# A change to a kernel

A Trainium2 kernel in Tile. Each change is traced through the code before it is run; then its result is given, and at the end why.

## The inputs

From the reference program:

~~~python
D_MODEL = 1024
BATCH = 1
SEQ = 256
DEPTH = 1
PLE_DIM = 256
MLA_HEADS = 8
QK_NOPE_DIM = 64
QK_ROPE_DIM = 32
V_HEAD_DIM = 64
Q_LORA_RANK = 384
KV_LORA_RANK = 256
ROPE_THETA = 10000.0
Q_BLOCK = 128
CONV_CHANNELS = 512
CONV_WIDTH = 31
MLA_WIDTH = MLA_HEADS * V_HEAD_DIM
D_MIX = MLA_WIDTH + CONV_CHANNELS
IN_PROJ_DIM = Q_LORA_RANK + KV_LORA_RANK + QK_ROPE_DIM + 2 * CONV_CHANNELS
D_FF = 2816
FFN_CONV_WIDTH = 3
NORM_EPS = 1e-6
DEPTH_2 = 2
CHUNK = 64
N_META = 16
DIFF_HEADS = 4
DIFF_HEAD_DIM = 64
DIFF_V_DIM = 2 * DIFF_HEAD_DIM
FOX_HEADS = 8
FOX_HEAD_DIM = 64
DIFF_QK_W = DIFF_HEADS * 2 * DIFF_HEAD_DIM
DIFF_V_W = DIFF_HEADS * DIFF_V_DIM
FOX_W = FOX_HEADS * FOX_HEAD_DIM
EVEN_IN_W = 2 * DIFF_QK_W + DIFF_V_W + 3 * FOX_W + FOX_HEADS
EVEN_MIX_W = DIFF_V_W + FOX_W
RET_HEADS = 4
RET_QK_DIM = D_MODEL // RET_HEADS
RET_V_DIM = 2 * RET_QK_DIM
RET_QK_W = RET_HEADS * RET_QK_DIM
RET_V_W = RET_HEADS * RET_V_DIM
RET_IN_W = 2 * RET_QK_W + 2 * RET_V_W
def setup_inputs(seed=0):
    out = dict(first_inputs(seed))
    for name, value in second_inputs(seed + 1).items():
        if name != "x":
            out[name + "_2"] = value
    return out
def setup_inputs(seed=0):
    import zlib
    import numpy as np
    out = dict(_drawn_inputs(seed))
    spreads = {}
    factors = {'g_q_a': 4.571,
     'g_kv_a': 3.035,
     'conv_b': 3.192,
     'conv_ln_b': 17.382,
     'ffn_dw_b': 8.0,
     'g_ple': 3.215,
     'diff_lambda_2': 5.55,
     'diff_subln_g_2': 35.53,
     'conv_ln_g': 2.726}
    for name, (base, spread) in spreads.items():
        noise = np.random.default_rng([zlib.crc32(name.encode()), seed]).standard_normal(out[name].shape)
        drawn = base * np.exp(spread * noise) if base else spread * noise
        out[name] = __import__('jax').numpy.asarray(drawn.astype(out[name].dtype))
    for name, factor in factors.items():
        out[name] = (out[name] * factor).astype(out[name].dtype)
    return out
~~~

## The kernel

This version passes the check below. Parts that the changes do not touch are left out, as marked.

~~~python
import math
from contextlib import ExitStack
import numpy as np
import concourse.bass as bass
import concourse.tile as tile
from concourse import mybir
from concourse._compat import with_exitstack
F32 = mybir.dt.float32
F32R = mybir.dt.float32r
I32 = mybir.dt.int32
AF = mybir.ActivationFunctionType
ALU = mybir.AluOpType
AX = mybir.AxisListType
P = 128
T = 256
NM = 16
T2 = T + NM
TX = T2 + 2
D = 1024
KD = D // P
DFF = 2816
KF1 = DFF // P
KF2 = 4096 // P
UB = 8
NEG = -1.0e30
LOW = 1500
LG = 3
LATE0 = 2
LATE1 = 2
WOL = 3
XL_ = 4
SMB = 5
UB_U = 3
TB_T = 4
TB_E = 3
PT = 17
EVEN_ORDER = (
# ... lines 38 to 40 left out
EVEN_START = {
# ... lines 42 to 46 left out
ALPHA = 4.0 ** 0.25
MLA_SCALE = 96.0 ** -0.5
LAM_INIT = 0.8 - 0.6 * math.exp(0.0)
COLS = [
    ("g_mix_pre", 8), ("g_q_a", 3), ("g_kv_a", 2), ("conv_w", 124), ("conv_b", 4),
    ("conv_ln_g", 4), ("conv_ln_b", 4), ("dw_w", 66), ("dw_b", 22),
    ("ln_g00", 8), ("ln_g01", 8), ("ln_g10", 8), ("ln_b00", 8), ("ln_b01", 8), ("ln_b10", 8),
    ("f_bias", 1), ("inv_freq", 1), ("turn", 1), ("phase", 1), ("sign", 1),
]
OFF = {}
_o = 0
for _n, _c in COLS:
    OFF[_n] = _o
    _o += _c
NCOLS = _o
ROWS = ["g_mix_post", "g_ffn_pre", "g_ffn_post", "g_ple", "ln_g11", "ln_b11"]
class Weights:
    def __init__(self, nc, wall, raw_p, h_p, l_p, ahead=1):
        self.nc, self.wall = nc, wall
        self.raw_p, self.h_p, self.l_p = raw_p, h_p, l_p
        self.ahead = ahead
        self.n_units = wall.shape[0]
        self.loaded = 0
        self.units = {}
        self.pos = 0
    def _load(self):
        nc, u = self.nc, self.loaded
        raw = self.raw_p.tile([P, UB * P], F32, tag="wraw", name="wraw")
        h = self.h_p.tile([P, UB * P], F32R, tag="wh", name="wh")
        lo = self.l_p.tile([P, UB * P], F32R, tag="wl", name="wl")
# ... lines 77 to 86 left out
        self.loaded += 1
    def take(self, n, width=1):
        out = []
        for _ in range(n):
            u, o = divmod(self.pos, UB)
            while self.loaded <= min(u + self.ahead, self.n_units - 1):
                self._load()
            h, lo = self.units[u]
            s = slice(o * P, (o + width) * P)
            out.append((h[:, s], lo[:, s]))
            self.pos += width
            self.units.pop(u - 12, None)
        return out
@with_exitstack
def tile_kernel(ctx: ExitStack, tc: tile.TileContext, A: dict, out: bass.AP, dbg=None, stop=None):
    nc = tc.nc
    PE, ACT, DVE, POOL = nc.tensor, nc.scalar, nc.vector, nc.gpsimd
    const = ctx.enter_context(tc.tile_pool(name="const", bufs=1))
    raw_p = ctx.enter_context(tc.tile_pool(name="raw_p", bufs=4))
    h_p = ctx.enter_context(tc.tile_pool(name="h_p", bufs=5))
    l_p = ctx.enter_context(tc.tile_pool(name="l_p", bufs=5))
    slot = ctx.enter_context(tc.tile_pool(name="slot", bufs=8))
    act1 = ctx.enter_context(tc.tile_pool(name="act1", bufs=1))
    tmp = ctx.enter_context(tc.tile_pool(name="tmp", bufs=4))
    sm_p = ctx.enter_context(tc.tile_pool(name="sm_p", bufs=2))
    tiny = ctx.enter_context(tc.tile_pool(name="tiny", bufs=2))
    psA = ctx.enter_context(tc.tile_pool(name="psA", bufs=3, space=bass.MemoryType.PSUM))
    psS = ctx.enter_context(tc.tile_pool(name="psS", bufs=2, space=bass.MemoryType.PSUM))
    psT = ctx.enter_context(tc.tile_pool(name="psT", bufs=2, space=bass.MemoryType.PSUM))
    psO = ctx.enter_context(tc.tile_pool(name="psO", bufs=1, space=bass.MemoryType.PSUM))
    W = Weights(nc, A["wall"], raw_p, h_p, l_p)
    def S(name, shape=None, dt=F32):
        return slot.tile(shape or [P, 8, T2], dt, tag="S", name=name)
    def Z(name, shape=None, dt=F32):
        return act1.tile(shape or [P, 8, T2], dt, tag="Z", bufs=2, name=name)
    def acc():
        return psA.tile([P, 512], F32, tag="acc", name="acc")
    def ps_s():
        return psS.tile([P, 512], F32, tag="ps", name="ps")
    def ps_t():
        return psT.tile([P, 512], F32, tag="pt", name="pt")
    def ps_o():
        return psO.tile([P, 512], F32, tag="po", name="po")
    def tt(n=T2, tag="t", bufs=TB_T):
        bufs = TB_E if tag == "e" else bufs
        return tmp.tile([P, n], F32, tag=tag, bufs=bufs, name=tag)
    def uu(n=512):
        return tmp.tile([P, n], F32, tag="u", bufs=UB_U, name="u")
    def col(n, name, bufs=2):
        return tiny.tile([P, n], F32, tag=name, bufs=bufs, name=name)
    def sm_t():
        return sm_p.tile([P, 416], F32, tag="sm", bufs=SMB, name="sm")
    def dump(name, ap):
        if dbg is not None and name in dbg:
            nc.sync.dma_start(out=dbg[name], in_=ap)
    active = []
    def start(gen):
        active.append(gen)
    def tick():
        for g in list(active):
            if next(g, "end") == "end":
                active.remove(g)
    def drain():
        while active:
            tick()
    xT = S("xT", [P, KD, T])
    cols = const.tile([P, NCOLS], F32, name="cols")
# ... lines 154 to 156 left out
    ident = const.tile([P, P], F32, name="ident")
# ... lines 158 to 168 left out
    ones = const.tile([P, P], F32, name="ones")
    DVE.memset(ones, 1.0)
    nhalf = const.tile([P, 8], F32, name="nhalf")
    POOL.memset(nhalf, -0.5)
    def C(name, i=0, n=1):
        o = OFF[name] + i
        return cols[:, o:o + n]
    def split(x, h, lo):
        ACT.copy(h, x)
        DVE.tensor_sub(lo, x, h.bitcast(F32))
    def split_g(x, g, h, lo):
        ACT.activation(h, x, AF.Copy, scale=g)
        DVE.scalar_tensor_tensor(lo, x, g, h.bitcast(F32), op0=ALU.mult, op1=ALU.subtract)
    def mm3(o, w, x, start, stop):
        wh, wl = w
        xh, xl = x
        PE.matmul(o, lhsT=wh, rhs=xh, start=start, stop=False)
        PE.matmul(o, lhsT=wh, rhs=xl, start=False, stop=False)
        PE.matmul(o, lhsT=wl, rhs=xh, start=False, stop=stop)
    def mm3x(o, w, x, start, stop):
        wh, wl = w
        xh, xl = x
        PE.matmul(o, lhsT=xh, rhs=wh, start=start, stop=False)
        PE.matmul(o, lhsT=xh, rhs=wl, start=False, stop=False)
        PE.matmul(o, lhsT=xl, rhs=wh, start=False, stop=stop)
    def wstat(n, k, x):
        o = acc()
        for kk in range(k):
            (w,) = W.take(1)
            mm3(o[:, :n], w, x(kk), kk == 0, kk == k - 1)
        return o
    def rpow(dst, src, mul, eps):
        n = src.shape[-1]
        v = col(8, "rpow", 4)[:, :n]
        DVE.tensor_scalar(v, src, mul, eps, op0=ALU.mult, op1=ALU.add)
        POOL.tensor_tensor(dst, v, nhalf[:, :n], ALU.pow)
    def bcast(ps, c, sl, isl=slice(0, P)):
        PE.matmul(ps[:, sl], lhsT=c.to_broadcast([P, P]), rhs=ident[:, isl], start=True, stop=True)
    def bcast256(c2, ps):
        for t in range(2):
            bcast(ps, c2[:, t:t + 1], slice(t * P, (t + 1) * P))
        return ps[:, :T]
    def colsum(ps, ci, src, tiles):
        for i, t0 in enumerate(tiles):
            PE.matmul(ps[:, ci + i:ci + i + 1], lhsT=src[:, t0:t0 + P], rhs=ones[:, 0:1],
                      start=True, stop=True)
    def rows(*names):
        t = S("rows", [P, 2, D])
        for i, n in enumerate(names):
            nc.sync.dma_start(out=t[:, i, :], in_=A["rows"][ROWS.index(n)].partition_broadcast(P))
        return t[:, 0, :], t[:, 1, :]
    def xsteps(k, x, banks, ncols=2):
        for kk in range(k):
            ws = W.take(ncols, 4)
            for t in range(2):
                for c in range(ncols):
                    mm3x(banks[t][c], ws[c], x(kk, t), kk == 0, False)
            yield
    def xlast(k, n, x, banks, ncols=2):
        ws = [W.take(ncols, 4) for _ in range(n)]
        for t in range(2):
            for c in range(ncols):
                for i in range(n):
                    mm3x(banks[t][c], ws[i][c], x(k - n + i, t), k == n and i == 0, i == n - 1)
            yield t
    def token_rstd(srcs, n, eps):
        sq = col(4, "tsq")
        for c, s in enumerate(srcs):
            junk = tmp.tile([P, 512], F32, tag="junk", bufs=1, name="junk")
            ACT.activation(junk, s, AF.Square, accum_out=sq[:, c:c + 1])
        DVE.tensor_add(sq[:, 2:3], sq[:, 0:1], sq[:, 1:2])
        r = col(1, "trs")
        rpow(r, sq[:, 2:3], 1.0 / n, eps)
        return r
    def to_T(src, c, h, lo, s):
        pt = ps_t()
        for i in range(4):
            PE.transpose(pt[:, i * P:(i + 1) * P], src[:, i * P:(i + 1) * P], ident)
        split(pt.rearrange("p (a b) -> p a b", b=P), h[:, 4 * c:4 * c + 4, s], lo[:, 4 * c:4 * c + 4, s])
    low = lambda: tc.high_priority(offset=-LOW)
    XH = act1.tile([P, KD, TX], F32R, tag="XH", name="XH")
    XL = act1.tile([P, KD, TX], F32R, tag="XL", name="XL")
    W._load()
    xtok = Z("xtok", [P, 2, D])
# ... lines 253 to 256 left out
    def xb1(kk):
        return XH[:, kk, :T], XL[:, kk, :T]
    conv = S("conv", [P, 2168])
    cpad = conv[:, 0:1144].rearrange("p (a t) -> p a t", a=4)
    cv = conv[:, 1144:2168].rearrange("p (a t) -> p a t", a=4)
    POOL.memset(cpad[:, :, 0:30], 0.0)
    PADC = 30
    dg = Z("dg", [P, PT, P])
    def conv_dve(j, i0, n, first):
        a = cv[:, j, :]
        w = C("conv_w", j * 31, 31)
        for i in range(i0, i0 + n):
            if first and i == i0:
                DVE.tensor_scalar(a, cpad[:, j, i:i + T], w[:, i:i + 1], C("conv_b", j), op0=ALU.mult, op1=ALU.add)
            else:
                DVE.scalar_tensor_tensor(a, cpad[:, j, i:i + T], w[:, i:i + 1], a, op0=ALU.mult, op1=ALU.add)
            yield
    def conv_pool(j, n):
        a = cv[:, j, :]
        w = C("conv_w", j * 31, 31)
        ACT.activation(a, cpad[:, j, 0:T], AF.Identity, scale=w[:, 0:1], bias=C("conv_b", j))
        for i in range(1, n):
            p = tt(T, "e")
            ACT.activation(p, cpad[:, j, i:i + T], AF.Copy, scale=w[:, i:i + 1])
            POOL.tensor_add(a, a, p)
    def run(*gens):
        gens = list(gens)
        while gens:
            for g in list(gens):
                if next(g, "end") == "end":
                    gens.remove(g)
    ss = col(4, "ss")
    for t in range(2):
        for c in range(2):
            junk = tmp.tile([P, 512], F32, tag="junk", bufs=1, name="junk")
# ... lines 292 to 315 left out
    TWO_PI = 2.0 * math.pi
    c1 = 6.28125
    c2 = float(np.float32(round((TWO_PI - c1) * 2 ** 19) / 2 ** 19))
# ... lines 319 to 326 left out
    DVE.tensor_scalar(n1, n0, 12582912.0, None, op0=ALU.add)
    DVE.tensor_scalar(n1, n1, -12582912.0, None, op0=ALU.add)
    for cc in (c1, c2, c3):
        DVE.scalar_tensor_tensor(ang, n1, -cc, ang, op0=ALU.mult, op1=ALU.add)
    DVE.tensor_scalar(ang, ang, C("phase"), 3.1415925, op0=ALU.add, op1=ALU.min)
    DVE.tensor_scalar(ang, ang, -3.1415925, C("sign"), op0=ALU.max, op1=ALU.mult)
    ACT.activation(trig, ang, AF.Sin)
    trigF = S("trigF", [P, 2, T])
    POOL.memset(trigF, 1.0)
    ACT.copy(trigF[64:128, 0, :], trig[64:128])
    ACT.copy(trigF[0:64, 1, :], trig[0:64])
    trig1 = tt(T)
    DVE.tensor_mul(trig1, trig, rstd1)
    def latent(j, hl, gname, sq):
        pk = wstat(T, KD, xb1)
        split_g(pk[:, :T], C(gname, j), hl[:, 0, j, :], hl[:, 1, j, :])
        if j == 0:
            ACT.activation(sq, pk[:, :T], AF.Square)
        else:
            q = tt(T, "g", 2)
            ACT.activation(q, pk[:, :T], AF.Square)
            DVE.tensor_add(sq, sq, q)
    def latent_rstd(sq, n, name, scale=1.0):
        pst = ps_o()
        colsum(pst, 0, sq, (0, P))
        v = col(2, "lv")
        DVE.tensor_mul(v, pst[:, 0:2], r1sq)
        w = col(2, "lw")
        rpow(w, v, 1.0 / n, 1e-6)
        r = col(2, name)
        DVE.scalar_tensor_tensor(r, w, scale, r1, op0=ALU.mult, op1=ALU.mult)
        return r
# ... lines 359 to 369 left out
    latent(1, qH, "g_q_a", qsq)
    ACT.copy(rkv_bc, bcast256(rkv, ps_s()))
    latent(2, qH, "g_q_a", qsq)
    kT = S("kT", [P, 8, T])
    qT = S("qT", [P, 8, T])
    vt = S("vt", [P, 2, 512])
    psel = ps_s()
    PE.matmul(psel[:, :T], lhsT=sel, rhs=kr, start=True, stop=True)
    kTv = kT.rearrange("p (a b) t -> p a b t", b=2)
    ACT.copy(kTv[64:128, :, 0, :], psel[64:128, :T].unsqueeze(1).to_broadcast([64, 4, T]))
    ACT.copy(kTv[0:64, :, 1, :], psel[0:64, :T].unsqueeze(1).to_broadcast([64, 4, T]))
    for j in range(4):
# ... lines 382 to 386 left out
    for kk in range(2):
# ... lines 388 to 393 left out
    FQ = trigF
# ... lines 395 to 401 left out
    mixH = S("mixH", [P, 8, T], F32R)
    mixL = S("mixL", [P, 8, T], F32R)
    TP = (slice(0, P), slice(P, 3 * P))
    mla_o = {}
    def mla_head(h):
        sc = ps_s()
        PE.matmul(sc[:, 0:P], lhsT=qT[:, h, 0:P], rhs=kT[:, h, 0:P], start=True, stop=True)
        PE.matmul(sc[:, P:3 * P], lhsT=qT[:, h, P:T], rhs=kT[:, h, :], start=True, stop=True)
        sm = sm_t()
        st = col(8, "mst", 4)
        for i, s in enumerate(TP):
            DVE.tensor_tensor_reduce(sm[:, s], sc[:, s], cmask[:, s], 1.0, NEG, op0=ALU.add,
                                     op1=ALU.max, accum_out=st[:, i:i + 1])
        DVE.tensor_scalar(st[:, 2:4], st[:, 0:2], -1.0, None, op0=ALU.mult)
        for i, s in enumerate(TP):
            ACT.activation(sm[:, s], sm[:, s], AF.Exp, bias=st[:, 2 + i:3 + i],
                           accum_out=st[:, 4 + i:5 + i])
        DVE.reciprocal(st[:, 6:8], st[:, 4:6])
        for i, s in enumerate(TP):
            POOL.tensor_scalar(sm[:, s], sm[:, s], st[:, 6 + i:7 + i], None, op0=ALU.mult)
        yield
        yield
        pt = ps_t()
        for i in range(3):
            PE.transpose(pt[:, i * P:(i + 1) * P], sm[:, i * P:(i + 1) * P], ident)
        pts = sm_p.tile([P, 384], F32, tag="pts", bufs=3, name="pts")
        ACT.copy(pts, pt[:, :384])
        yield
        e = h % 2
        if e == 0:
            mla_o[h // 2] = ps_o()
        o = mla_o[h // 2][64 * e:64 * e + 64]
        vs = slice(64 * h, 64 * h + 64)
        PE.matmul(o[:, 0:T], lhsT=vt[:, 0, vs], rhs=pts[:, 0:T], start=True, stop=False)
        PE.matmul(o[:, P:T], lhsT=vt[:, 1, vs], rhs=pts[:, T:384], start=False, stop=True)
        if e:
            split(mla_o[h // 2][:, :T], mixH[:, h // 2, :], mixL[:, h // 2, :])
    for h in range(8):
        ps = wstat(T, 3, lambda kk: (qH[:, 0, kk, :], qH[:, 1, kk, :]))
        DVE.tensor_mul(qT[:, h, :], ps[:, :T], FQ[:, h % 2, :])
        tick()
        start(mla_head(h))
    tick()
    g_post, g_fpre = rows("g_mix_post", "g_ffn_pre")
    banks = [[acc(), acc()], [acc(), None]]
    wo = xsteps(KD - WOL, lambda kk, t: (mixH[:, kk, t * P:(t + 1) * P], mixL[:, kk, t * P:(t + 1) * P]), banks)
    tick()
    tick()
    drain()
    banks[1][1] = ps_o()
    for _ in range(min(4, KD - WOL)):
        next(wo)
    gg = S("gg", [P, D])
    POOL.tensor_mul(gg, g_post, g_fpre)
    xg = S("xg", [P, 2, D])
    for t in range(2):
        POOL.tensor_mul(xg[:, t, :], xtok[:, t, :], g_fpre)
    pT = S("pT", [P, 2, T])
    nc.sync.dma_start(out=pT, in_=A["pT"])
    pHL = S("pHL", [P, 2, 2, T], F32R)
    split(pT, pHL[:, 0], pHL[:, 1])
    csq = S("csq", [P, 4, T])
    cs = tt(T, "rb", 2)
    cq = tt(T, "rb", 2)
    for j in (0, 2, 1, 3):
        ACT.activation(csq[:, j, :], cv[:, j, :], AF.Square)
        if j == 2:
            POOL.tensor_add(cs, cv[:, 0, :], cv[:, 2, :])
            POOL.tensor_add(cq, csq[:, 0, :], csq[:, 2, :])
        elif j:
            DVE.tensor_add(cs, cs, cv[:, j, :])
            DVE.tensor_add(cq, cq, csq[:, j, :])
    pst = ps_t()
    colsum(pst, 0, cs, (0, P))
    colsum(pst, 2, cq, (0, P))
    st = col(16, "cst", 1)
    DVE.tensor_scalar(st[:, 0:4], pst[:, 0:4], 1.0 / 512, None, op0=ALU.mult)
    DVE.tensor_mul(st[:, 4:6], st[:, 0:2], st[:, 0:2])
    DVE.tensor_sub(st[:, 6:8], st[:, 2:4], st[:, 4:6])
    DVE.tensor_scalar(st[:, 6:8], st[:, 6:8], 0.0, 1e-6, op0=ALU.max, op1=ALU.add)
    POOL.tensor_tensor(st[:, 8:10], st[:, 6:8], nhalf[:, 0:2], ALU.pow)
    DVE.tensor_mul(st[:, 10:12], st[:, 0:2], st[:, 8:10])
    rc_bc = tt(T)
    mr_bc = tt(T)
    ACT.copy(rc_bc, bcast256(st[:, 8:10], ps_t()))
    ACT.copy(mr_bc, bcast256(st[:, 10:12], ps_t()))
    for j in range(4):
        DVE.tensor_mul(cv[:, j, :], cv[:, j, :], rc_bc)
        DVE.tensor_sub(cv[:, j, :], cv[:, j, :], mr_bc)
        ACT.activation(cv[:, j, :], cv[:, j, :], AF.Silu, scale=C("conv_ln_g", j), bias=C("conv_ln_b", j))
        split(cv[:, j, :], mixH[:, 4 + j, :], mixL[:, 4 + j, :])
    dump("mixH", mixH.bitcast(F32))
    dump("mixL", mixL.bitcast(F32))
    for _ in wo:
        pass
    e_t = S("e", [P, 2, D])
    h1 = Z("h1", [P, 2, D])
    r2 = col(2, "r2")
    def ple(t, ps):
        s = slice(t * P, (t + 1) * P)
        for kk in range(2):
            for c in range(2):
                mm3x(ps[c], wple[2 * kk + c], (pHL[:, 0, kk, s], pHL[:, 1, kk, s]), kk == 0, kk == 1)
    wple, ple_ps = None, []
    for t in xlast(KD, WOL, lambda kk, t: (mixH[:, kk, t * P:(t + 1) * P], mixL[:, kk, t * P:(t + 1) * P]), banks):
        r = token_rstd(banks[t], D, 1e-6)
        hgs = []
        for c in range(2):
            s = slice(512 * c, 512 * c + 512)
            hg = uu()
            DVE.scalar_tensor_tensor(hg, banks[t][c], r, gg[:, s], op0=ALU.mult, op1=ALU.mult)
            DVE.tensor_add(hg, hg, xg[:, t, s])
            hgs.append(hg)
        for c in range(2):
            s = slice(512 * c, 512 * c + 512)
            DVE.scalar_tensor_tensor(h1[:, t, s], banks[t][c], r, g_post[:, s], op0=ALU.mult, op1=ALU.mult)
            POOL.tensor_add(h1[:, t, s], h1[:, t, s], xtok[:, t, s])
        if t == 1:
            wple = W.take(4, 4)
            ple_ps.append([ps_s(), ps_s()])
            ple(0, ple_ps[0])
        for c in range(2):
            to_T(hgs[c], c, XH, XL, slice(t * P, (t + 1) * P))
        sq = col(4, "hsq")
        for c in range(2):
            junk = tmp.tile([P, 512], F32, tag="junk", bufs=1, name="junk")
            ACT.activation(junk, h1[:, t, 512 * c:512 * c + 512], AF.Square, accum_out=sq[:, c:c + 1])
        DVE.tensor_add(sq[:, 2:3], sq[:, 0:1], sq[:, 1:2])
        rpow(r2[:, t:t + 1], sq[:, 2:3], 1.0 / D, 1e-6)
    ple_ps.append([acc(), acc()])
    ple(1, ple_ps[1])
    dump("h1", h1)
    g_ple, g_fpost = rows("g_ple", "g_ffn_post")
    r2_bc = act1.tile([P, T2], F32, tag="mu", name="r2_bc")[:, :T]
    hid = []
# ... lines 537 to 540 left out
        ACT.activation(y, gs, AF.Identity, scale=C("dw_w", 3 * m + 2), bias=C("dw_b", m))
# ... lines 542 to 549 left out
    for m in range(KF1):
# ... lines 551 to 557 left out
        if m == 1:
            for t in range(2):
                r = token_rstd(ple_ps[t], D, 1e-6)
                for c in range(2):
                    s = slice(512 * c, 512 * c + 512)
                    DVE.scalar_tensor_tensor(e_t[:, t, s], ple_ps[t][c], r, g_ple[:, s], op0=ALU.mult, op1=ALU.mult)
            dump("e", e_t)
    def xhid(kk, t):
        s = slice(t * P, (t + 1) * P)
        return hid[kk // 4][:, 0, kk % 4, s], hid[kk // 4][:, 1, kk % 4, s]
    banks = [[acc(), acc()], [acc(), ps_o()]]
    for _ in xsteps(KF1 - XL_, xhid, banks):
        pass
    h2 = Z("h2", [P, 2, D])
    GH = S("GH", [P, KD, T], F32R)
    GL = S("GL", [P, KD, T], F32R)
    meta = const.tile([P, KD, NM], F32, name="meta")
# ... lines 575 to 577 left out
    def h2_part(t):
        r = token_rstd(banks[t], D, 1e-6)
        for c in range(2):
            s = slice(512 * c, 512 * c + 512)
            DVE.scalar_tensor_tensor(h2[:, t, s], banks[t][c], r, g_fpost[:, s], op0=ALU.mult, op1=ALU.mult)
            DVE.tensor_add(h2[:, t, s], h2[:, t, s], h1[:, t, s])
    def h2_T(t):
        for c in range(2):
            to_T(h2[:, t, 512 * c:512 * c + 512], c, GH, GL, slice(t * P, (t + 1) * P))
# ... lines 587 to 616 left out
    def xb2(kk):
        return XH[:, kk, :T2], XL[:, kk, :T2]
# ... lines 619 to 631 left out
    mixH = S("mixH", [P, 8, T2], F32R)
    mixL = S("mixL", [P, 8, T2], F32R)
    hp = Z("hp", [P, KD, T2])
    g08 = const.tile([P, P], F32, name="g08")
    lam = const.tile([P, 1], F32, name="lam")
    R0, R1 = slice(NM, NM + P), slice(NM + P, T2)
    PARTS = (slice(0, 144), slice(144, 416))
    MP = (slice(0, NM),)
    def lam_prep():
        DVE.tensor_scalar(g08, tab[:, 1664:1792], 1.0 - LAM_INIT, None, op0=ALU.mult)
        lp = tt(P)
        lv = tab[:, 1792:2048].rearrange("p (a b d) -> p a b d", a=2, b=2)
        DVE.tensor_mul(lp.rearrange("p (a d) -> p a d", a=2), lv[:, :, 0, :], lv[:, :, 1, :])
        ls = col(4, "ls", 1)
        DVE.reduce_sum(ls[:, 0:2], lp.rearrange("p (a d) -> p a d", a=2), axis=AX.X)
        ACT.activation(ls[:, 2:4], ls[:, 0:2], AF.Exp)
        DVE.tensor_scalar(lam, ls[:, 2:3], ls[:, 3:4], LAM_INIT, op0=ALU.subtract, op1=ALU.add)
    def to_V(vT, dst01, dstm):
        pt = ps_t()
        PE.transpose(pt[:, 0:P], vT[:, R0], ident)
        PE.transpose(pt[:, P:2 * P], vT[:, R1], ident)
        PE.transpose(pt[0:NM, 2 * P:3 * P], vT[:, 0:NM], ident)
        dst01(pt[:, 0:2 * P].rearrange("p (a b) -> p a b", a=2))
        DVE.tensor_copy(dstm, pt[0:NM, 2 * P:3 * P])
    def scores(sc, q, k):
        PE.matmul(sc[:, 0:144], lhsT=q[:, R0], rhs=k[:, 0:144], start=True, stop=True)
        PE.matmul(sc[:, 144:416], lhsT=q[:, R1], rhs=k[:, 0:T2], start=True, stop=True)
    def softmax_exp(sc, bias, parts, st, i0):
        n = len(parts)
        sm = sm_t()
        for i, s in enumerate(parts):
            DVE.tensor_tensor_reduce(sm[:, s], sc[:, s], bias[i], 1.0, NEG, op0=ALU.add, op1=ALU.max,
                                     accum_out=st[:, i0 + i:i0 + i + 1])
        DVE.tensor_scalar(st[:, i0 + 4:i0 + 4 + n], st[:, i0:i0 + n], -1.0, None, op0=ALU.mult)
        for i, s in enumerate(parts):
            ACT.activation(sm[:, s], sm[:, s], AF.Exp, bias=st[:, i0 + 4 + i:i0 + 5 + i],
                           accum_out=st[:, i0 + 8 + i:i0 + 9 + i])
        DVE.reciprocal(st[:, i0 + 12:i0 + 12 + n], st[:, i0 + 8:i0 + 8 + n])
        return sm
    def st16():
        return col(16, "st", 6)
    def ptm_t():
        return sm_p.tile([NM, 512], F32, tag="ptm", bufs=2, name="ptm")
    def p_T(pd, ptm_ps):
        pt = ps_t()
        PE.transpose(pt[:, 0:P], pd[:, 16:144], ident)
        PE.transpose(pt[:, P:2 * P], pd[:, 160:288], ident)
        PE.transpose(pt[:, 2 * P:3 * P], pd[:, 288:416], ident)
        PE.transpose(ptm_ps[0:NM, 0:P], pd[:, 0:16], ident)
        PE.transpose(ptm_ps[0:NM, P:2 * P], pd[:, 144:160], ident)
        pts = sm_p.tile([P, 384], F32, tag="pts", bufs=3, name="pts")
        ACT.copy(pts, pt[:, :384])
        return pts
    def dbias(h):
        b = tab[:, h * T2:(h + 1) * T2]
        return (b[:, P:T2], b)
    def diff_head(h):
        st = [st16(), st16()]
        sms = []
# ... lines 691 to 703 left out
        pm_ = ps_s()
        pts = p_T(sm0, pm_)
# ... lines 706 to 716 left out
        jk = tmp.tile([P, 512], F32, tag="junk", bufs=1, name="junk")
# ... lines 718 to 726 left out
        pt = ps_t()
        for i in range(2):
            PE.transpose(pt[:, i * P:(i + 1) * P], os_[:, i * P:(i + 1) * P], ident)
        split(pt[:, :T], mixH[:, h, NM:T2], mixL[:, h, NM:T2])
    def meta_T(pd):
        pt = ps_t()
        PE.transpose(pt[0:NM, 0:P], pd[:, 0:NM], ident)
        ptm = ptm_t()
        ACT.copy(ptm[:, 0:P], pt[0:NM, 0:P])
        return ptm
    def diff_meta():
        st = [st16(), st16()]
        sms = []
# ... lines 740 to 759 left out
        jk = tmp.tile([P, 512], F32, tag="junk", bufs=1, name="junk")
# ... lines 761 to 766 left out
        pt = ps_t()
# ... lines 768 to 770 left out
    def fox_pair(j):
        sms = []
        for e in range(2):
            st = st16()
            sc = ps_s()
            h = 2 * j + e
            scores(sc, qf[0:66, h, :], kf[0:66, h, :])
            sm = softmax_exp(sc, (fmask[:, P:T2], fmask), PARTS, st, 0)
            for i, s in enumerate(PARTS):
                POOL.tensor_scalar(sm[:, s], sm[:, s], st[:, 12 + i:13 + i], None, op0=ALU.mult)
            sms.append(sm)
        yield
        yield
        pm_ = ps_s()
        pts = [p_T(sms[e], pm_[:, e * 256:(e + 1) * 256]) for e in range(2)]
        ptm = ptm_t()
        ACT.copy(ptm, pm_[0:NM, :])
        yield
        po = ps_o()
        for e in range(2):
# ... lines 791 to 797 left out
        st = st16()
# ... lines 799 to 803 left out
        sm = softmax_exp(sc, (fmeta,), MP, st, 0)
# ... lines 805 to 818 left out
    def v_flush():
        while vT_prev:
            j, vT = vT_prev.pop()
            s = slice(j * P, (j + 1) * P)
            to_V(vT, lambda v: ACT.copy(V01[:, :, s], v), Vm[0:NM, s])
    def v_block(j):
        ps = wstat(T2, KD, xb2)
        v_flush()
        vT = tt(T2, "g", 2)
        ACT.copy(vT, ps[:, :T2])
        vT_prev.append((j, vT))
    def forget():
        ps = wstat(T2, KD, xb2)
        fx = tt(T2)[0:8]
        ACT.activation(fx, ps[0:8, :T2], AF.Identity, bias=C("f_bias")[0:8])
        fa = tt(T2)[0:8]
        DVE.scalar_tensor_tensor(fa, fx, -1.0, fx, op0=ALU.mult, op1=ALU.max)
        ACT.activation(fa, fa, AF.Exp, scale=-1.0)
        ACT.activation(fa, fa, AF.Ln, bias=ones[0:8, 0:1])
        DVE.scalar_tensor_tensor(fx, fx, 0.0, fa, op0=ALU.min, op1=ALU.subtract)
        return fx
    def forget_cum(lf):
        pt = ps_t()
# ... lines 842 to 856 left out
    def dq_block(h):
        ps = wstat(T2, KD, xb2)
        ACT.mul(dqk[:, 0, h, :], ps[:, :T2], 0.125)
    def dk_block(h):
        ps = wstat(T2, KD, xb2)
        DVE.tensor_copy(dqk[:, 1, h, :], ps[:, :T2])
    def fq_block(j):
        ps = wstat(T2, KD, xb2)
        ACT.mul(qf[0:64, 2 * j, :], ps[0:64, :T2], 0.125)
        ACT.mul(qf[0:64, 2 * j + 1, :], ps[64:128, :T2], 0.125)
    def fk_block(j):
        ps = wstat(T2, KD, xb2)
        DVE.tensor_copy(kf[0:64, 2 * j, :], ps[0:64, :T2])
        DVE.tensor_copy(kf[0:64, 2 * j + 1, :], ps[64:128, :T2])
# ... lines 871 to 875 left out
        elif kind in ("dv", "fv"):
# ... lines 877 to 902 left out
    class LN:
        def __init__(self, g, b, lo, eps=1e-5):
            self.g, self.b, self.lo = g, b, lo
            self.n = T2 - lo
            self.z = Z("z", [P, KD, T2])
            self.s = act1.tile([P, T2], F32, tag="lns", name="lns")
            self.q = act1.tile([P, T2], F32, tag="lnq", name="lnq")
            self.pend = []
            self.step = 0
# ... lines 912 to 943 left out
        def spread(self):
            lo, st = self.lo, self.st
            tiles = (NM, NM + P) if lo else (0, P, T2 - P)
            self.mu = act1.tile([P, T2], F32, tag="mu", name="mu")
            self.rs = act1.tile([P, T2], F32, tag="rs", name="rs")
# ... lines 949 to 957 left out
        def residual(self):
            if not self.res:
                return
            k = self.res.pop(0)
            v = self.z[:, k, self.lo:T2]
            POOL.tensor_sub(v, v, self.mu[:, self.lo:T2])
            POOL.tensor_mul(v, v, self.rs[:, self.lo:T2])
            ACT.activation(hp[:, k, self.lo:T2], v, AF.Identity, scale=C(self.g, k), bias=C(self.b, k))
# ... lines 966 to 971 left out
            def evac():
                gb = col(2, "gbc", 3)
                ACT.copy(gb, ps[:, n:n + 2])
                u = tt(T2, "e")[:, :n]
                DVE.scalar_tensor_tensor(u, self.mu[:, lo:T2], gb[:, 0:1], ps[:, :n], op0=ALU.mult, op1=ALU.add)
                DVE.tensor_mul(u, u, self.rs[:, lo:T2])
                fin(u, gb[:, 1:2])
# ... lines 979 to 989 left out
    def wstat_late(k, late, x, n, each):
        ps = [acc() for _ in range(LG)]
        for a, b in ((0, k - late), (k - late, k)):
            for m in range(LG):
                for kk in range(a, b):
                    (w,) = W.take(1)
                    mm3(ps[m][:, :n], w, x(kk), kk == 0, kk == k - 1)
                if a:
                    each(m, ps[m])
        for m in range(LG, KD):
            each(m, wstat(n, k, x))
    def ffn1(ln, lo):
        n = T2 - lo
        hid = []
        for m in range(KF2):
            if m % 4 == 0:
                hid.append(S("hid", [P, 2, 4, n], F32R))
            def fin(r, b, m=m):
                ACT.activation(r, r, AF.Relu, bias=b)
                ACT.activation(r, r, AF.Square)
                split(r, hid[m // 4][:, 0, m % 4, :], hid[m // 4][:, 1, m % 4, :])
            ln.product(lo, fin)
        return hid
# ... lines 1013 to 1022 left out
    RV = [S("rv", [P, D * 2]), S("rv", [P, D * 2])]
    RVm = S("rvm", [P, D * 2])
    for m in range(8):
        ln.product(NM, lambda u, b, m=m: ACT.activation(rq_t[:, m, :], u, AF.Identity, bias=b))
# ... lines 1027 to 1034 left out
        st = sm_t()
# ... lines 1036 to 1053 left out
        st, stm = ret_s[h]
# ... lines 1055 to 1075 left out
        rb = tt(T2, "rb", 2)[:, :T]
# ... lines 1077 to 1079 left out
    def rv_flush():
        while rv_pend:
            m, vT = rv_pend.pop(0)
            s = slice(m * P, (m + 1) * P)
            def both(v):
                ACT.copy(RV[0][:, s], v[:, 0])
                DVE.tensor_copy(RV[1][:, s], v[:, 1])
            to_V(vT, both, RVm[0:NM, s])
    def rv_fin(m, u, b):
        vT = tt(T2, "g", 2)
        ACT.activation(vT, u, AF.Identity, bias=b)
        rv_pend.append((m, vT))
    def rg_fin(h, v, u, b):
        ot, rb = ret_o[h]
        ACT.activation(u, u, AF.Silu, bias=b)
        on = tt(T2, "os", 2)[:, :T]
        DVE.tensor_mul(on, ot[:, v, :], rb)
        DVE.tensor_mul(on, on, u)
        split(on, yHL[h][:, 0, v, :], yHL[h][:, 1, v, :])
    RET_START = {4: 0, 9: 1, 13: 2, 18: 3}
# ... lines 1100 to 1115 left out
        ln.product(NM, lambda u, b, h=h, v=v: rg_fin(h, v, u, b))
# ... lines 1117 to 1132 left out
    gr = Z("gr", [P, 2, D])
    for i, n in enumerate(("ln_g11", "ln_b11")):
        nc.sync.dma_start(out=gr[:, i, :], in_=A["rows"][ROWS.index(n)].partition_broadcast(P))
    banks = [[acc(), acc()], [acc(), ps_o()]]
    for _ in xsteps(KF2 - XL_, xhid, banks):
        pass
    for t in xlast(KF2, XL_, xhid, banks):
        bs = col(12, "bs").rearrange("p (a b) -> p a b", a=2)
        for c in range(2):
# ... lines 1142 to 1158 left out
def _blk(w):
    k, m = w.shape
    return w.reshape(k // P, P, m // P, P)
def _wstat(w):
    return _blk(w).transpose(2, 0, 1, 3).reshape(-1, P, P)
def _xstat(w):
    return _blk(w).transpose(0, 2, 1, 3).reshape(-1, P, P)
def _late(w, late):
    b = _blk(w).transpose(2, 0, 1, 3)
    k = b.shape[1] - late
    return np.concatenate([b[:LG, :k].reshape(-1, P, P), b[:LG, k:].reshape(-1, P, P), b[LG:].reshape(-1, P, P)])
def _fm(v):
    return np.ascontiguousarray(v.reshape(-1, P).T)
def host(i):
# ... lines 1173 to 1190 left out
    gu = np.stack([gate.reshape(KF1, KD, P, P), up.reshape(KF1, KD, P, P)], 1).reshape(-1, P, P)
# ... lines 1192 to 1195 left out
            for k, h in EVEN_ORDER]
    parts = [
        _wstat(np.concatenate(first, 1)), _wstat(kb), _xstat(vb), _wstat(np.concatenate(qb, 1)),
        _xstat(i["w_o"][0]), _xstat(i["w_ple_proj"][0]), gu, _xstat(i["w_ffn_down"][0]),
        _xstat(plg[:, :512]), _xstat(plg[:, 512:]),
        _wstat(np.concatenate(even, 1)), _late(i["even_w_out_2"][0], LATE0),
        _wstat(i["ffn_w1_2"][0]), _wstat(i["ffn_w2_2"][0]),
# ... lines 1203 to 1215 left out
    ln_g, ln_b = i["ln_g_2"], i["ln_b_2"]
    fb = np.zeros((P, 1), np.float32)
    fb[:8, 0] = i["even_f_bias_2"][0]
    vals = {
        "g_mix_pre": _fm(i["g_mix_pre"][0]), "g_q_a": _fm(i["g_q_a"][0]), "g_kv_a": _fm(i["g_kv_a"][0]),
        "conv_w": i["conv_w"][0].reshape(31, 4, P).transpose(2, 1, 0).reshape(P, 124),
        "conv_b": _fm(i["conv_b"][0]), "conv_ln_g": _fm(i["conv_ln_g"][0]), "conv_ln_b": _fm(i["conv_ln_b"][0]),
        "dw_w": i["ffn_dw_w"][0].reshape(3, KF1, P).transpose(2, 1, 0).reshape(P, 66),
        "dw_b": _fm(i["ffn_dw_b"][0]),
        "ln_g00": _fm(ln_g[0, 0]), "ln_g01": _fm(ln_g[0, 1]), "ln_g10": _fm(ln_g[1, 0]),
# ... lines 1226 to 1229 left out
        "sign": np.where(is_sin & (r < 16), -1.0, 1.0).astype(np.float32)[:, None],
    }
    cols = np.concatenate([vals[n] for n, _ in COLS], 1)
    rows = np.stack([i["g_mix_post"][0], i["g_ffn_pre"][0], i["g_ffn_post"][0], i["g_ple"][0], ln_g[1, 1], ln_b[1, 1]])
    tri = np.where(np.arange(P)[None, :] <= np.arange(P)[:, None], 0.0, NEG).astype(np.float32)
    cmask = np.concatenate([tri, np.zeros((P, P), np.float32), tri], 1)
    q = 144 + np.arange(P)[:, None]
    kk = np.arange(T2)[None, :]
# ... lines 1238 to 1271 left out
def kernel(**inputs):
# ... lines 1273 to 1278 left out
    for name, a in arrs.items():
        feed[f"in_{name}_dram"] = a
        A[name] = nc.dram_tensor(f"in_{name}_dram", a.shape, mybir.dt.from_np(a.dtype), kind="ExternalInput").ap()
    out = nc.dram_tensor("out_0_dram", (T, D), F32, kind="ExternalOutput").ap()
# ... lines 1283 to 1287 left out
~~~

## The check

Each version is built for the chip and then run in the instruction-level simulator with its race detector on. The run must end, and the outputs must be finite and agree with the reference within bounds. A version can fail by a data race, a semaphore race, a deadlock, NaN or inf, wrong values, a read of memory that it has not written, or a refusal by the build. The simulator fills memory that was never written with NaN and refuses most reads of bytes that still belong to an earlier tile. Tile gives a tile its slot at its first write; tiles of one tag take their slots in the order in which the code first writes them, while other ready work may be reordered; a deadlock over slots is found when the kernel is built.

## Change 1, to the kernel above

~~~diff
--- before.py
+++ after.py
@@ -29,8 +29,14 @@
 LATE1 = 2
 WOL = 3
 XL_ = 4
-SMB = 5
-UB_U = 3
+SMB = 4
+WO_ORDER = [4, 5, 6, 7, 0, 1, 2, 3]
+WO_SKIP = 1
+CLN = {3: (0, 2), 4: (1,), 5: (3,)}
+NA = 4
+NT = 1
+DIA = 3
+UB_U = 2
 TB_T = 4
 TB_E = 3
 PT = 17
@@ -48,7 +54,7 @@
 MLA_SCALE = 96.0 ** -0.5
 LAM_INIT = 0.8 - 0.6 * math.exp(0.0)
 COLS = [
-    ("g_mix_pre", 8), ("g_q_a", 3), ("g_kv_a", 2), ("conv_w", 124), ("conv_b", 4),
+    ("g_mix_pre", 8), ("g_ffn_pre", 8), ("g_q_a", 3), ("g_kv_a", 2), ("conv_w", 124), ("conv_b", 4),
     ("conv_ln_g", 4), ("conv_ln_b", 4), ("dw_w", 66), ("dw_b", 22),
     ("ln_g00", 8), ("ln_g01", 8), ("ln_g10", 8), ("ln_b00", 8), ("ln_b01", 8), ("ln_b10", 8),
     ("f_bias", 1), ("inv_freq", 1), ("turn", 1), ("phase", 1), ("sign", 1),
@@ -59,7 +65,7 @@
     OFF[_n] = _o
     _o += _c
 NCOLS = _o
-ROWS = ["g_mix_post", "g_ffn_pre", "g_ffn_post", "g_ple", "ln_g11", "ln_b11"]
+ROWS = ["g_mix_post", "g_ffn_post", "g_ple", "ln_g11", "ln_b11"]
 class Weights:
     def __init__(self, nc, wall, raw_p, h_p, l_p, ahead=1):
         self.nc, self.wall = nc, wall
@@ -110,9 +116,9 @@
     tmp = ctx.enter_context(tc.tile_pool(name="tmp", bufs=4))
     sm_p = ctx.enter_context(tc.tile_pool(name="sm_p", bufs=2))
     tiny = ctx.enter_context(tc.tile_pool(name="tiny", bufs=2))
-    psA = ctx.enter_context(tc.tile_pool(name="psA", bufs=3, space=bass.MemoryType.PSUM))
+    psA = ctx.enter_context(tc.tile_pool(name="psA", bufs=NA, space=bass.MemoryType.PSUM))
     psS = ctx.enter_context(tc.tile_pool(name="psS", bufs=2, space=bass.MemoryType.PSUM))
-    psT = ctx.enter_context(tc.tile_pool(name="psT", bufs=2, space=bass.MemoryType.PSUM))
+    psT = ctx.enter_context(tc.tile_pool(name="psT", bufs=NT, space=bass.MemoryType.PSUM))
     psO = ctx.enter_context(tc.tile_pool(name="psO", bufs=1, space=bass.MemoryType.PSUM))
     W = Weights(nc, A["wall"], raw_p, h_p, l_p)
     def S(name, shape=None, dt=F32):
@@ -240,11 +246,22 @@
         r = col(1, "trs")
         rpow(r, sq[:, 2:3], 1.0 / n, eps)
         return r
-    def to_T(src, c, h, lo, s):
+    def diag2(c2):
+        d = tmp.tile([P, 2, P], F32, tag="dia", bufs=DIA, name="dia")
+        for i in range(2):
+            ACT.activation(d[:, i, :], ident, AF.Copy, scale=c2[:, i:i + 1])
+        return d
+    def scaled_T(o, src, dia):
+        PE.matmul(o, lhsT=src, rhs=dia, start=True, stop=True)
+    def to_T(src, c, h, lo, s, g=None):
         pt = ps_t()
         for i in range(4):
             PE.transpose(pt[:, i * P:(i + 1) * P], src[:, i * P:(i + 1) * P], ident)
-        split(pt.rearrange("p (a b) -> p a b", b=P), h[:, 4 * c:4 * c + 4, s], lo[:, 4 * c:4 * c + 4, s])
+        if g is None:
+            split(pt.rearrange("p (a b) -> p a b", b=P), h[:, 4 * c:4 * c + 4, s], lo[:, 4 * c:4 * c + 4, s])
+        else:
+            for i in range(4):
+                split_g(pt[:, i * P:(i + 1) * P], C(g, 4 * c + i), h[:, 4 * c + i, s], lo[:, 4 * c + i, s])
     low = lambda: tc.high_priority(offset=-LOW)
     XH = act1.tile([P, KD, TX], F32R, tag="XH", name="XH")
     XL = act1.tile([P, KD, TX], F32R, tag="XL", name="XL")
@@ -331,7 +348,9 @@
     DVE.tensor_scalar(ang, ang, C("phase"), 3.1415925, op0=ALU.add, op1=ALU.min)
     DVE.tensor_scalar(ang, ang, -3.1415925, C("sign"), op0=ALU.max, op1=ALU.mult)
     ACT.activation(trig, ang, AF.Sin)
-    trigF = S("trigF", [P, 2, T])
+    tfv = S("tfv", [P, 1536])
+    trigF = tfv[:, 0:512].rearrange("p (a t) -> p a t", a=2)
+    vt = tfv[:, 512:1536].rearrange("p (a t) -> p a t", a=2)
     POOL.memset(trigF, 1.0)
     ACT.copy(trigF[64:128, 0, :], trig[64:128])
     ACT.copy(trigF[0:64, 1, :], trig[0:64])
@@ -372,7 +391,6 @@
     latent(2, qH, "g_q_a", qsq)
     kT = S("kT", [P, 8, T])
     qT = S("qT", [P, 8, T])
-    vt = S("vt", [P, 2, 512])
     psel = ps_s()
     PE.matmul(psel[:, :T], lhsT=sel, rhs=kr, start=True, stop=True)
     kTv = kT.rearrange("p (a b) t -> p a b t", b=2)
@@ -417,13 +435,12 @@
             ACT.activation(sm[:, s], sm[:, s], AF.Exp, bias=st[:, 2 + i:3 + i],
                            accum_out=st[:, 4 + i:5 + i])
         DVE.reciprocal(st[:, 6:8], st[:, 4:6])
-        for i, s in enumerate(TP):
-            POOL.tensor_scalar(sm[:, s], sm[:, s], st[:, 6 + i:7 + i], None, op0=ALU.mult)
+        dia = diag2(st[:, 6:8])
         yield
         yield
         pt = ps_t()
         for i in range(3):
-            PE.transpose(pt[:, i * P:(i + 1) * P], sm[:, i * P:(i + 1) * P], ident)
+            scaled_T(pt[:, i * P:(i + 1) * P], sm[:, i * P:(i + 1) * P], dia[:, min(i, 1), :])
         pts = sm_p.tile([P, 384], F32, tag="pts", bufs=3, name="pts")
         ACT.copy(pts, pt[:, :384])
         yield
@@ -436,100 +453,104 @@
         PE.matmul(o[:, P:T], lhsT=vt[:, 1, vs], rhs=pts[:, T:384], start=False, stop=True)
         if e:
             split(mla_o[h // 2][:, :T], mixH[:, h // 2, :], mixL[:, h // 2, :])
+    cst = col(32, "cst", 1)
+    def conv_sums(j):
+        q = tt(T)
+        ACT.activation(q, cv[:, j, :], AF.Square)
+        pst = ps_t()
+        colsum(pst, 0, cv[:, j, :], (0, P))
+        colsum(pst, 2, q, (0, P))
+        DVE.tensor_copy(cst[:, 16 + 4 * j:20 + 4 * j], pst[:, 0:4])
+    def conv_norm():
+        st = cst
+        DVE.reduce_sum(st[:, 0:4], st[:, 16:32].rearrange("p (j a) -> p a j", a=4), axis=AX.X)
+        DVE.tensor_scalar(st[:, 0:4], st[:, 0:4], 1.0 / 512, None, op0=ALU.mult)
+        DVE.tensor_mul(st[:, 4:6], st[:, 0:2], st[:, 0:2])
+        DVE.tensor_sub(st[:, 6:8], st[:, 2:4], st[:, 4:6])
+        DVE.tensor_scalar(st[:, 6:8], st[:, 6:8], 0.0, 1e-6, op0=ALU.max, op1=ALU.add)
+        POOL.tensor_tensor(st[:, 8:10], st[:, 6:8], nhalf[:, 0:2], ALU.pow)
+        DVE.tensor_mul(st[:, 10:12], st[:, 0:2], st[:, 8:10])
+        yield
+        pb = ps_t()
+        for i in range(2):
+            for t in range(2):
+                bcast(pb, st[:, 8 + 2 * i + t:9 + 2 * i + t], slice(i * T + t * P, i * T + t * P + P))
+        rc = uu()
+        ACT.copy(rc, pb)
+        for j in range(4):
+            DVE.tensor_mul(cv[:, j, :], cv[:, j, :], rc[:, 0:T])
+            DVE.tensor_sub(cv[:, j, :], cv[:, j, :], rc[:, T:2 * T])
+            ACT.activation(cv[:, j, :], cv[:, j, :], AF.Silu, scale=C("conv_ln_g", j), bias=C("conv_ln_b", j))
+            split(cv[:, j, :], mixH[:, 4 + j, :], mixL[:, 4 + j, :])
+            if j % 2:
+                yield
+    def conv_ln(h):
+        for j in CLN.get(h, ()):
+            conv_sums(j)
+        if h == max(CLN):
+            start(conv_norm())
     for h in range(8):
         ps = wstat(T, 3, lambda kk: (qH[:, 0, kk, :], qH[:, 1, kk, :]))
         DVE.tensor_mul(qT[:, h, :], ps[:, :T], FQ[:, h % 2, :])
         tick()
         start(mla_head(h))
-    tick()
-    g_post, g_fpre = rows("g_mix_post", "g_ffn_pre")
-    banks = [[acc(), acc()], [acc(), None]]
-    wo = xsteps(KD - WOL, lambda kk, t: (mixH[:, kk, t * P:(t + 1) * P], mixL[:, kk, t * P:(t + 1) * P]), banks)
-    tick()
-    tick()
-    drain()
-    banks[1][1] = ps_o()
-    for _ in range(min(4, KD - WOL)):
-        next(wo)
-    gg = S("gg", [P, D])
-    POOL.tensor_mul(gg, g_post, g_fpre)
-    xg = S("xg", [P, 2, D])
-    for t in range(2):
-        POOL.tensor_mul(xg[:, t, :], xtok[:, t, :], g_fpre)
-    pT = S("pT", [P, 2, T])
+        conv_ln(h)
+    g_post, _ = rows("g_mix_post")
+    banks = [[acc(), acc()], [acc(), acc()]]
+    def xmix(kk, t):
+        k = WO_ORDER[kk]
+        return mixH[:, k, t * P:(t + 1) * P], mixL[:, k, t * P:(t + 1) * P]
+    wo = xsteps(KD - WOL, xmix, banks)
+    h = 8
+    while active or h <= max(CLN):
+        tick()
+        conv_ln(h)
+        if h - 8 >= WO_SKIP:
+            next(wo, None)
+        h += 1
+    pT = uu().rearrange("p (a t) -> p a t", a=2)
     nc.sync.dma_start(out=pT, in_=A["pT"])
     pHL = S("pHL", [P, 2, 2, T], F32R)
     split(pT, pHL[:, 0], pHL[:, 1])
-    csq = S("csq", [P, 4, T])
-    cs = tt(T, "rb", 2)
-    cq = tt(T, "rb", 2)
-    for j in (0, 2, 1, 3):
-        ACT.activation(csq[:, j, :], cv[:, j, :], AF.Square)
-        if j == 2:
-            POOL.tensor_add(cs, cv[:, 0, :], cv[:, 2, :])
-            POOL.tensor_add(cq, csq[:, 0, :], csq[:, 2, :])
-        elif j:
-            DVE.tensor_add(cs, cs, cv[:, j, :])
-            DVE.tensor_add(cq, cq, csq[:, j, :])
-    pst = ps_t()
-    colsum(pst, 0, cs, (0, P))
-    colsum(pst, 2, cq, (0, P))
-    st = col(16, "cst", 1)
-    DVE.tensor_scalar(st[:, 0:4], pst[:, 0:4], 1.0 / 512, None, op0=ALU.mult)
-    DVE.tensor_mul(st[:, 4:6], st[:, 0:2], st[:, 0:2])
-    DVE.tensor_sub(st[:, 6:8], st[:, 2:4], st[:, 4:6])
-    DVE.tensor_scalar(st[:, 6:8], st[:, 6:8], 0.0, 1e-6, op0=ALU.max, op1=ALU.add)
-    POOL.tensor_tensor(st[:, 8:10], st[:, 6:8], nhalf[:, 0:2], ALU.pow)
-    DVE.tensor_mul(st[:, 10:12], st[:, 0:2], st[:, 8:10])
-    rc_bc = tt(T)
-    mr_bc = tt(T)
-    ACT.copy(rc_bc, bcast256(st[:, 8:10], ps_t()))
-    ACT.copy(mr_bc, bcast256(st[:, 10:12], ps_t()))
-    for j in range(4):
-        DVE.tensor_mul(cv[:, j, :], cv[:, j, :], rc_bc)
-        DVE.tensor_sub(cv[:, j, :], cv[:, j, :], mr_bc)
-        ACT.activation(cv[:, j, :], cv[:, j, :], AF.Silu, scale=C("conv_ln_g", j), bias=C("conv_ln_b", j))
-        split(cv[:, j, :], mixH[:, 4 + j, :], mixL[:, 4 + j, :])
-    dump("mixH", mixH.bitcast(F32))
-    dump("mixL", mixL.bitcast(F32))
     for _ in wo:
         pass
     e_t = S("e", [P, 2, D])
     h1 = Z("h1", [P, 2, D])
     r2 = col(2, "r2")
+    ple_ps = []
     def ple(t, ps):
         s = slice(t * P, (t + 1) * P)
         for kk in range(2):
             for c in range(2):
                 mm3x(ps[c], wple[2 * kk + c], (pHL[:, 0, kk, s], pHL[:, 1, kk, s]), kk == 0, kk == 1)
-    wple, ple_ps = None, []
-    for t in xlast(KD, WOL, lambda kk, t: (mixH[:, kk, t * P:(t + 1) * P], mixL[:, kk, t * P:(t + 1) * P]), banks):
+    def h1_part(t):
         r = token_rstd(banks[t], D, 1e-6)
-        hgs = []
-        for c in range(2):
-            s = slice(512 * c, 512 * c + 512)
-            hg = uu()
-            DVE.scalar_tensor_tensor(hg, banks[t][c], r, gg[:, s], op0=ALU.mult, op1=ALU.mult)
-            DVE.tensor_add(hg, hg, xg[:, t, s])
-            hgs.append(hg)
         for c in range(2):
             s = slice(512 * c, 512 * c + 512)
             DVE.scalar_tensor_tensor(h1[:, t, s], banks[t][c], r, g_post[:, s], op0=ALU.mult, op1=ALU.mult)
-            POOL.tensor_add(h1[:, t, s], h1[:, t, s], xtok[:, t, s])
-        if t == 1:
-            wple = W.take(4, 4)
-            ple_ps.append([ps_s(), ps_s()])
-            ple(0, ple_ps[0])
+            DVE.tensor_add(h1[:, t, s], h1[:, t, s], xtok[:, t, s])
+    def h1_T(t):
         for c in range(2):
-            to_T(hgs[c], c, XH, XL, slice(t * P, (t + 1) * P))
+            to_T(h1[:, t, 512 * c:512 * c + 512], c, XH, XL, slice(t * P, (t + 1) * P), "g_ffn_pre")
+    def h1_rms(t):
         sq = col(4, "hsq")
         for c in range(2):
             junk = tmp.tile([P, 512], F32, tag="junk", bufs=1, name="junk")
             ACT.activation(junk, h1[:, t, 512 * c:512 * c + 512], AF.Square, accum_out=sq[:, c:c + 1])
         DVE.tensor_add(sq[:, 2:3], sq[:, 0:1], sq[:, 1:2])
         rpow(r2[:, t:t + 1], sq[:, 2:3], 1.0 / D, 1e-6)
+    for t in xlast(KD, WOL, xmix, banks):
+        if t == 1:
+            wple = W.take(4, 4)
+            ple_ps.append([ps_s(), ps_s()])
+            ple(0, ple_ps[0])
+            h1_T(0)
+        h1_part(t)
     ple_ps.append([acc(), acc()])
     ple(1, ple_ps[1])
+    h1_T(1)
+    h1_rms(0)
+    h1_rms(1)
     dump("h1", h1)
     g_ple, g_fpost = rows("g_ple", "g_ffn_post")
     r2_bc = act1.tile([P, T2], F32, tag="mu", name="r2_bc")[:, :T]
@@ -565,7 +586,7 @@
     def xhid(kk, t):
         s = slice(t * P, (t + 1) * P)
         return hid[kk // 4][:, 0, kk % 4, s], hid[kk // 4][:, 1, kk % 4, s]
-    banks = [[acc(), acc()], [acc(), ps_o()]]
+    banks = [[acc(), acc()], [acc(), acc()]]
     for _ in xsteps(KF1 - XL_, xhid, banks):
         pass
     h2 = Z("h2", [P, 2, D])
@@ -672,13 +693,14 @@
         return col(16, "st", 6)
     def ptm_t():
         return sm_p.tile([NM, 512], F32, tag="ptm", bufs=2, name="ptm")
-    def p_T(pd, ptm_ps):
+    def p_T(pd, ptm_ps, tr=None):
         pt = ps_t()
-        PE.transpose(pt[:, 0:P], pd[:, 16:144], ident)
-        PE.transpose(pt[:, P:2 * P], pd[:, 160:288], ident)
-        PE.transpose(pt[:, 2 * P:3 * P], pd[:, 288:416], ident)
-        PE.transpose(ptm_ps[0:NM, 0:P], pd[:, 0:16], ident)
-        PE.transpose(ptm_ps[0:NM, P:2 * P], pd[:, 144:160], ident)
+        tr = tr or (lambda o, src, i: PE.transpose(o, src, ident))
+        tr(pt[:, 0:P], pd[:, 16:144], 0)
+        tr(pt[:, P:2 * P], pd[:, 160:288], 1)
+        tr(pt[:, 2 * P:3 * P], pd[:, 288:416], 1)
+        tr(ptm_ps[0:NM, 0:P], pd[:, 0:16], 0)
+        tr(ptm_ps[0:NM, P:2 * P], pd[:, 144:160], 1)
         pts = sm_p.tile([P, 384], F32, tag="pts", bufs=3, name="pts")
         ACT.copy(pts, pt[:, :384])
         return pts
@@ -776,13 +798,12 @@
             h = 2 * j + e
             scores(sc, qf[0:66, h, :], kf[0:66, h, :])
             sm = softmax_exp(sc, (fmask[:, P:T2], fmask), PARTS, st, 0)
-            for i, s in enumerate(PARTS):
-                POOL.tensor_scalar(sm[:, s], sm[:, s], st[:, 12 + i:13 + i], None, op0=ALU.mult)
-            sms.append(sm)
+            sms.append((sm, diag2(st[:, 12:14])))
         yield
         yield
         pm_ = ps_s()
-        pts = [p_T(sms[e], pm_[:, e * 256:(e + 1) * 256]) for e in range(2)]
+        pts = [p_T(sm, pm_[:, e * 256:(e + 1) * 256], lambda o, src, i: scaled_T(o, src, dia[:, i, :]))
+               for e, (sm, dia) in enumerate(sms)]
         ptm = ptm_t()
         ACT.copy(ptm, pm_[0:NM, :])
         yield
@@ -1133,7 +1154,7 @@
     gr = Z("gr", [P, 2, D])
     for i, n in enumerate(("ln_g11", "ln_b11")):
         nc.sync.dma_start(out=gr[:, i, :], in_=A["rows"][ROWS.index(n)].partition_broadcast(P))
-    banks = [[acc(), acc()], [acc(), ps_o()]]
+    banks = [[acc(), acc()], [acc(), acc()]]
     for _ in xsteps(KF2 - XL_, xhid, banks):
         pass
     for t in xlast(KF2, XL_, xhid, banks):
@@ -1196,7 +1217,7 @@
             for k, h in EVEN_ORDER]
     parts = [
         _wstat(np.concatenate(first, 1)), _wstat(kb), _xstat(vb), _wstat(np.concatenate(qb, 1)),
-        _xstat(i["w_o"][0]), _xstat(i["w_ple_proj"][0]), gu, _xstat(i["w_ffn_down"][0]),
+        _xstat(i["w_o"][0].reshape(KD, P, D)[WO_ORDER].reshape(D, D)), _xstat(i["w_ple_proj"][0]), gu, _xstat(i["w_ffn_down"][0]),
         _xstat(plg[:, :512]), _xstat(plg[:, 512:]),
         _wstat(np.concatenate(even, 1)), _late(i["even_w_out_2"][0], LATE0),
         _wstat(i["ffn_w1_2"][0]), _wstat(i["ffn_w2_2"][0]),
@@ -1217,7 +1238,7 @@
     fb = np.zeros((P, 1), np.float32)
     fb[:8, 0] = i["even_f_bias_2"][0]
     vals = {
-        "g_mix_pre": _fm(i["g_mix_pre"][0]), "g_q_a": _fm(i["g_q_a"][0]), "g_kv_a": _fm(i["g_kv_a"][0]),
+        "g_mix_pre": _fm(i["g_mix_pre"][0]), "g_ffn_pre": _fm(i["g_ffn_pre"][0]), "g_q_a": _fm(i["g_q_a"][0]), "g_kv_a": _fm(i["g_kv_a"][0]),
         "conv_w": i["conv_w"][0].reshape(31, 4, P).transpose(2, 1, 0).reshape(P, 124),
         "conv_b": _fm(i["conv_b"][0]), "conv_ln_g": _fm(i["conv_ln_g"][0]), "conv_ln_b": _fm(i["conv_ln_b"][0]),
         "dw_w": i["ffn_dw_w"][0].reshape(3, KF1, P).transpose(2, 1, 0).reshape(P, 66),
@@ -1230,7 +1251,7 @@
         "sign": np.where(is_sin & (r < 16), -1.0, 1.0).astype(np.float32)[:, None],
     }
     cols = np.concatenate([vals[n] for n, _ in COLS], 1)
-    rows = np.stack([i["g_mix_post"][0], i["g_ffn_pre"][0], i["g_ffn_post"][0], i["g_ple"][0], ln_g[1, 1], ln_b[1, 1]])
+    rows = np.stack([i["g_mix_post"][0], i["g_ffn_post"][0], i["g_ple"][0], ln_g[1, 1], ln_b[1, 1]])
     tri = np.where(np.arange(P)[None, :] <= np.arange(P)[:, None], 0.0, NEG).astype(np.float32)
     cmask = np.concatenate([tri, np.zeros((P, P), np.float32), tri], 1)
     q = 144 + np.arange(P)[:, None]
~~~

### Trace

**Step 1. The diff in order.**
- Constants: `SMB` 5→4, `UB_U` 3→2, new `WO_ORDER`, `WO_SKIP`, `CLN`, `NA`=4, `NT`=1, `DIA`=3.
- `COLS` and `vals` gain `g_ffn_pre` (8 columns). `ROWS` and the host stack lose it.
- PSUM pools become acc 4, ps 2, pt 1, po 1.
- New `diag2` (tag `dia`) and `scaled_T`; `to_T` takes a gain.
- `trigF` and `vt` become views of one slot tile `tfv`.
- `mla_head` and `fox_pair` normalise through a diagonal matmul.
- Conv statistics and norm move into the head loop; `wo` starts on conv blocks, and `w_o` is permuted.
- `gg`, `xg`, `csq` and `hg` go. h1 is transposed directly, and `pT` uses tag `u`.
- `banks` take four acc tiles. `p_T` gets a `tr` argument.

**Step 2. Space.** PSUM: 4+2+1+1 = 8 banks, which is all that the Trainium skill's PSUM page gives per partition. SBUF removed: one `sm` (416·4 = 1664 B) and one `u` (2048 B), 3712 B. Added: `dia` 3·1024 = 3072 B, cols 32 B, and `cst` 16 more floats (64 B), 3168 B. The total shrinks. `tfv` is 1536 floats, below the 2176 of tag `S`.

**Step 3. Column and row names.** Is an index left stale? `OFF` is built from `COLS`, `C` goes by name, and `vals` is concatenated in `COLS` order. `ROWS.index(n)` follows the new five-row stack in the same order: post, ffn_post, ple, g11, b11. `rows("g_mix_post")` fills only `t[:, 0, :]`; the other half is bound to `_` and never read. No unwritten read arises.

**Step 4. `tfv`.** trigF is columns 0:512 and vt is 512:1536, disjoint. `POOL.memset(trigF, 1.0)` writes only the first. vt now shares the life of FQ, which ends in the q loop, while vt is read to the last head. One slot replaces two, so pressure falls.

**Step 5. The diagonal algebra.** `scaled_T` gives out[m,n] = Σk src[k,m]·dia[k,n] = src[n,m]·c[n], the scaled transpose. In MLA, i=0 uses dia 0, and i=1,2 use dia 1 through `min(i, 1)`; this matches `TP` = (0:128), (128:384). In fox, columns 16:144 and 0:16 belong to part 0, and 160:416 and 144:160 to part 1; indices 0,1,1,0,1 agree. `diag2(st[:, 12:14])` reads the two reciprocals, since `i0`=0 and n=2. The meta product has M=16, N=128 and goes to partitions 0:16. Several start=True matmuls share a bank, but each is a finished single-matmul group, so clearing bits spoils nothing. The lambda's `dia` is called within its own comprehension trip, so late binding does not bite.

**Step 6. Slots of `dia` and `sm` in MLA.** Head h starts in trip h, and its ticks fall in trips h+1 to h+4. Scores and dia come at h+1, the transpose at h+3. In trip 3, head 0 reads its dia before head 2 writes one, because `active` is oldest first. Two or three dia tiles and at most three sm tiles suffice; 3 and 4 hold.

**Step 7. Slots in fox.** A pair takes two sm and two dia at its first tick, and reads them at its third. Could pair B, one tick later, lock up? B's second dia waits for A's first, read by A's `p_T`. That needs `pm_` from tag ps, behind B's two `sc` tiles. Those are released by the DVE reduction into sm tiles 3 and 4, which exist and do not need dia. `ACT.copy(pts, ...)` can be scheduled ahead of the waiting activation. No cycle. EVEN_START and the diff_head body are partly left out, so the tightest sm overlap with SMB=4 cannot be counted.

**Step 8. One pt slot.** Does a printed path keep two pt tiles open? `p_T` copies out before the second call; `to_T`, `to_V` and `meta_T` each write and evacuate one; `conv_sums` copies to cst; `conv_norm` copies `pb` to rc with no yield between. None hold two. spread, forget_cum, ret_head and similar are left out.

**Step 9. Conv statistics.** `conv_sums(j)` writes pst 0:2 (sums over channels, both token tiles) and 2:4 (squares), then cst 16+4j to 20+4j. CLN covers j = 0,2 at h=3, 1 at h=4, 3 at h=5, so all of 16:32 is written before the reduction. The view `p (j a) -> p a j` reduces j innermost and gives four columns. Columns 8:10 are rstd, 10:12 mean·rstd. The broadcasts read 8,9 into pb 0:256 and 10,11 into 256:512; `rc[:, 0:T]` and `rc[:, T:2 * T]` agree. Conv writes to `cv` are launched in left-out lines; in the printed code nothing shows them later than the head loop.

**Step 10. conv_norm against wo.** It starts in trip 5. Trip 6 does the statistics, trip 7 blocks j=0,1, and h=8 blocks j=2,3. `next(wo, None)` first runs at h=9, with k=4. Heads end at h=11, so wo makes three steps (4,5,6) inside; the remaining steps are 7 and 0. `xlast` takes 1,2,3, after head 7's split at h=11. Every mix read follows its write in code. Host rows are permuted by the same `WO_ORDER`, so step kk meets its own weight block. Each step takes 8 blocks, so W.take order is unchanged. Whether `i["w_o"]` is a numpy array that accepts list indexing is in host/kernel, partly left out.

**Step 11. acc and po.** Four banks tiles follow the q products, and no other acc comes between. `ple_ps` for t=1 takes the slots of banks[0], released after `h1_part(0)`. That leaves two for the gate/up products. po is held only from an even head to the following odd head's split. For w_ffn_down, four tiles fill four slots, after the ple tiles are read at m=1.

**Step 12. h1 path.** h1 = banks·r·g_post + xtok is written on DVE, then transposed. With g, `split_g` scales feature (4c+i)·128+p by `C(g, 4c+i)`, matching `_fm`. The result equals the old (..)·g_fpre. PSUM is read by ACT and DVE as one tensor input each. `h1_T(0)` comes after `h1_part(0)`, emitted at t=0. `h1_rms` writes r2 before its later readers. `wple` is bound at t=1, after the xlast weights were consumed.

**Step 13. Tag `u`.** rc is read to the end of conv_norm, pT is read by one split; two slots serve both. Whether ffn_evac needs a third is left out.

**Step 14. Weighing.** No printed line yields a fault. The riskiest new access is wo reading mixH blocks 4 to 7 early, and it is closed by the tick counts and `if h - 8 >= WO_SKIP:`. What remains is slot pressure in left-out code with pt at one and sm at four. The forecast is a pass.

Verdict before the run: it passes the check (chance of passing: 76 in 100).

### Result

The version passed the check.

## Why change 1 passed

A near version read memory that it had not written, or went out of bounds:

~~~text
RuntimeError: Attempt to read data for sbuf tensor mixH_1021 (id: 164) accessed memory that's potentially conflicting with
  - xT_94 (line 125, id: 6)
~~~

From that version to this one:

~~~diff
--- before.py
+++ after.py
@@ -32,6 +32,6 @@
 SMB = 4
 WO_ORDER = [4, 5, 6, 7, 0, 1, 2, 3]
-WO_SKIP = 0
-CLN = {5: (0, 2), 6: (1,), 7: (3,)}
+WO_SKIP = 1
+CLN = {3: (0, 2), 4: (1,), 5: (3,)}
 NA = 4
 NT = 1
~~~

The most fragile access is `wo` reading conv blocks of `mixH` inside the drain loop, because `WO_ORDER` makes blocks 4 to 7 its first reads.

With `CLN = {3: (0, 2), 4: (1,), 5: (3,)}`, `conv_norm` starts in trip 5. It does its statistics in trip 6, writes blocks 4 and 5 in trip 7, and writes 6 and 7 at h=8. With `WO_SKIP = 1`, `if h - 8 >= WO_SKIP:` first allows `next(wo, None)` at h=9. Every block is therefore written before it is read.

In the near version, `conv_norm` starts in trip 7, does its statistics at h=8 and writes blocks 4 and 5 only at h=9. `WO_SKIP = 0` lets `wo` read block 4 at h=8. `mixH` already held its slot through the heads' splits, but block 4 still had its earlier owner's bytes. This matches the message, "sbuf tensor mixH_1021" conflicting with `xT_94`. The message names no block, so block 4 is likely.

By count, either changed line alone would keep the order (not run).

The deciding rule comes from the code's tick order and from the stated check: most reads of bytes still belonging to an earlier tile are refused, and the message shows that this one was. Tile orders a read after writes already in the code; it cannot supply a write that comes later.

On a chip. No chip run of this version is shown, and a pass in the simulator leaves that open.

The trace in hindsight. Step 10 decided it. Its counts hold: first `wo` read at h=9, three steps (4, 5, 6) inside the loop, then 7 and 0, and 1, 2, 3 in `xlast`.

One phrase in step 11 is too wide: "po is held only from an even head to the following odd head's split". `latent_rstd` and `fox_pair` also take `ps_o()`.

Step 7 leaned on a guess about scheduling ("can be scheduled ahead") and on an assumed one-tick offset. Steps 7, 8, 9, 10 and 13 left doubts on unprinted lines: sm overlap, pt holders, the `cv` writes, the list indexing of `w_o`, and `u` in ffn_evac. The pass settles these for the build and simulator only.

To carry over. When a consumer generator is moved into a drain loop beside its producer, count for each block the tick that writes it and the first trip that reads it, with the actual start and skip constants.
